# A change to a kernel

A Trainium2 kernel in raw Bass. Each change is traced through the code before it is run; then its result is given, and at the end why.

## The inputs

From the reference program:

~~~python
D_MODEL = 1024
BATCH = 1
SEQ = 1024
DEPTH = 2
DEC_BATCH = 1
DEC_SEQ = 512
PAST_LEN = 128
GRID_W = 64
NA_HEADS = 8
NA_HEAD_DIM = 64
NA_WIN_ROWS = 8
NA_WIN_COLS = 16
NA_W = NA_HEADS * NA_HEAD_DIM
CONV_CH = 512
CONV_WIDTH = 31
MLA_HEADS = 8
MLA_NOPE = 64
MLA_ROPE = 32
MLA_V = 64
Q_LORA = 256
KV_LORA = 128
ROPE_THETA = 10000.0
ATTN_BLOCK = 128
MLA_W = MLA_HEADS * MLA_V
FNET_GROUPS = 4
FNET_GROUP_DIM = 128
FNET_W = FNET_GROUPS * FNET_GROUP_DIM
PLE_DIM = 256
EPS = 1e-6
N_EVEN = (DEPTH + 1) // 2
N_ODD = DEPTH // 2
EVEN_SPLITS = (NA_W, NA_W, NA_W, NA_W, CONV_CH, CONV_CH, CONV_CH)
ODD_SPLITS = (Q_LORA, KV_LORA, MLA_ROPE, MLA_W, FNET_W, FNET_W)
EVEN_IN = sum(EVEN_SPLITS)
ODD_IN = sum(ODD_SPLITS)
kernel_name = "hybrid_natten_conformer_mla_fnet_encoder"
_drawn_inputs = setup_inputs
def setup_inputs(seed: int = 0) -> dict:
    key = jax.random.key(seed)
    ks = jax.random.split(key, 24)
    f32 = jnp.float32
    def nrm(k, shape, fan_in):
        return jax.random.normal(k, shape, f32) * (fan_in ** -0.5)
    def gain(k, shape):
        return 1.0 + 0.02 * jax.random.normal(k, shape, f32)
    return {
        "x_prompt": jax.random.normal(ks[0], (BATCH, SEQ, D_MODEL), f32),
        "x_sample": jax.random.normal(ks[1], (DEC_BATCH, DEC_SEQ, D_MODEL), f32),
        "p_prompt": jax.random.normal(ks[2], (DEPTH, BATCH, SEQ, PLE_DIM), f32),
        "p_sample": jax.random.normal(ks[3], (DEPTH, DEC_BATCH, DEC_SEQ, PLE_DIM), f32),
        "g_pre": gain(ks[4], (DEPTH, D_MODEL)),
        "g_post": gain(ks[5], (DEPTH, D_MODEL)),
        "w_ple": nrm(ks[6], (DEPTH, PLE_DIM, D_MODEL), PLE_DIM),
        "w_ple_gate": nrm(ks[7], (DEPTH, D_MODEL, D_MODEL), D_MODEL),
        "w_in_e": nrm(ks[8], (N_EVEN, D_MODEL, EVEN_IN), D_MODEL),
        "rpb": 0.1 * jax.random.normal(ks[9], (N_EVEN, NA_HEADS, 2 * NA_WIN_ROWS - 1, 2 * NA_WIN_COLS - 1), f32),
        "dw_w": nrm(ks[10], (N_EVEN, CONV_WIDTH, CONV_CH), CONV_WIDTH),
        "dw_b": 0.02 * jax.random.normal(ks[11], (N_EVEN, CONV_CH), f32),
        "cln_g": gain(ks[12], (N_EVEN, CONV_CH)),
        "cln_b": 0.02 * jax.random.normal(ks[13], (N_EVEN, CONV_CH), f32),
        "w_out_e": nrm(ks[14], (N_EVEN, NA_W + CONV_CH, D_MODEL), NA_W + CONV_CH),
        "w_in_o": nrm(ks[15], (N_ODD, D_MODEL, ODD_IN), D_MODEL),
        "q_norm_g": gain(ks[16], (N_ODD, Q_LORA)),
        "kv_norm_g": gain(ks[17], (N_ODD, KV_LORA)),
        "w_uq": nrm(ks[18], (N_ODD, Q_LORA, MLA_HEADS * (MLA_NOPE + MLA_ROPE)), Q_LORA),
        "w_ukv": nrm(ks[19], (N_ODD, KV_LORA, MLA_HEADS * (MLA_NOPE + MLA_V)), KV_LORA),
        "w_out_o": nrm(ks[20], (N_ODD, MLA_W + FNET_W, D_MODEL), MLA_W + FNET_W),
    }
def setup_inputs(seed=0):
    import zlib
    import numpy as np
    out = dict(_drawn_inputs(seed))
    spreads = {}
    factors = {'g_post': 2.951,
     'rpb': 3.265,
     'cln_g': 3.467,
     'cln_b': 3.714,
     'q_norm_g': 8.0,
     'kv_norm_g': 8.0}
    for name, (base, spread) in spreads.items():
        noise = np.random.default_rng([zlib.crc32(name.encode()), seed]).standard_normal(out[name].shape)
        drawn = base * np.exp(spread * noise) if base else spread * noise
        out[name] = __import__('jax').numpy.asarray(drawn.astype(out[name].dtype))
    for name, factor in factors.items():
        out[name] = (out[name] * factor).astype(out[name].dtype)
    return out
~~~

## The kernel

This version passes the check below. Parts that the changes do not touch are left out, as marked.

~~~python
import math
from contextlib import ExitStack
import concourse.bass as bass
from concourse import mybir
import numpy as np
F32 = mybir.dt.float32
F32R = mybir.dt.float32r
ALU = mybir.AluOpType
ACT = mybir.ActivationFunctionType
AX = mybir.AxisListType
P = 128
D = 1024
SEQS = (1024, 512)
TOK = sum(SEQS)
NT = TOK // P
NB = TOK // 512
# ... lines 17 to 19 left out
DH = 64
# ... lines 21 to 38 left out
class Ctx:
# ... lines 40 to 49 left out
    def end(self):
# ... lines 51 to 81 left out
    def region(self, start):
        return Region(self.nc, start)
    def sb(self, name, shape, dt=F32):
        return self.stack.enter_context(self.nc.sbuf_tensor(name, shape, dt))
# ... lines 86 to 92 left out
        self.nc, self.at = nc, start
    def sb(self, name, shape, dt=F32):
        off = -(-self.at // 32) * 32
        self.at = off + 4 * math.prod(shape[1:])
        return self.nc.alloc_sbuf_tensor_at(name, list(shape), dt, offset=off)
# ... lines 98 to 146 left out
def project(g, pe, name, fm, order, psum, unit0, free, done, banks=8, width=HALF, step=None):
# ... lines 148 to 168 left out
def in_even(g, na, os):
    nc = g.nc
    names = ["u0", "u1", "q", "v", "k", "ga", "gb"]
    sb = g.region(g.after_rows).sb
# ... lines 173 to 208 left out
    stats, pooled, yrow, y_tanhed, urow, cln_ready, mixed = [
# ... lines 210 to 339 left out
    def _(pool):
        def mix(j):
            u = GB + j
            pool.wait_ge(urow, j + 1)
            pool.wait_ge(ev_dve, by_dve[u + 1])
            at = stage[:, slot[u] % 4]
            pool.tensor_tensor(at, at, yb[j % 3], ALU.mult).then_inc(mixed, 1)
# ... lines 347 to 573 left out
class Pipeline:
# ... lines 575 to 581 left out
    def give(self, eng, *names):
        for n in names:
            if self.CREDIT[n]:
                eng.sem_inc(self[n], self.CREDIT[n])
# ... lines 586 to 623 left out
NA_QPOS = [4 * b + cb for b, cb in NA_TILE]
# ... lines 625 to 672 left out
def natten(g, even, rows, os):
    nc = g.nc
    with ExitStack() as st:
        region = g.region(g.base)
        sb = lambda name, shape, dt=F32: region.sb("na_" + name, shape, dt)
# ... lines 678 to 686 left out
        S = sb("s", [P, 3, 384])
        PT = [sb("pt_hi", [P, 2, 6, P], F32R), sb("pt_lo", [P, 2, 6, P], F32R)]
# ... lines 689 to 703 left out
        scored, minned, exped, turned = sem("scored"), sem("minned"), sem("exped"), sem("turned")
        hi, lo, weighed, copied, back, inverted, normed = [sem(n) for n in ("hi", "lo", "weighed", "copied", "back", "inverted", "normed")]
# ... lines 706 to 890 left out
        def _(dve):
# ... lines 892 to 908 left out
            def norm(u):
# ... lines 910 to 919 left out
                t0, t1 = NA_QPOS[2 * i], NA_QPOS[2 * i + 1]
# ... lines 921 to 940 left out
        region = g.region(OP_ROWS)
        self.inb = region.sb(f"op{l}_in", [P, 2, 4, HALF])
        self.end = region.at
        before = len(g.sems)
# ... lines 945 to 986 left out
        at = g.region(g.after_rows).sb
        self.p = [at(pre + "p_hi", [P, 2, PLE], F32R), at(pre + "p_lo", [P, 2, PLE], F32R)]
        at = g.region(OP_ROWS + 28672).sb
        second = [at(pre + "w_ple_hi1", [P, 2 * HALF], F32R), at(pre + "w_ple_lo1", [P, 2 * HALF], F32R)]
        at = g.region(PLE_AT).sb
# ... lines 992 to 1023 left out
def out_proj(g, l, rows, ple):
# ... lines 1025 to 1027 left out
    with ExitStack() as st:
        inb, rows_in, side_in, hi, lo = rows.inb, rows.rows_in, rows.side_in, rows.hi, rows.lo
        mix = g.region(rows.end).sb(pre + "mix", [P, 2, HALF])
        region = g.region(rows.end + 8 * D)
        sb = lambda name, shape, dt=F32: region.sb(pre + name, shape, dt)
# ... lines 1033 to 1038 left out
        gpost_in, mixed = sem("gpost_in"), sem("mixed")
# ... lines 1040 to 1069 left out
        def _(sp):
            def load(t):
                s = t % 2
                if t >= 2:
                    sp.wait_ge(mixed, t - 1)
                sp.dma_start(inb[:, s, 0], tiles_of(g.attn[l], t)).then_inc(rows_in[s], 16)
                if l == 1 or t >= 2:
                    rows.load_gate(sp, t)
# ... lines 1078 to 1273 left out
def gate(g, l, ple, od, os, spent):
# ... lines 1275 to 1277 left out
    with ExitStack() as st:
        region = g.region(OP_ROWS)
        sb = lambda name, shape, dt=F32: region.sb(pre + name, shape, dt)
# ... lines 1281 to 1294 left out
        h_rows, turned, copied = sem("h_rows"), sem("turned"), sem("copied")
# ... lines 1296 to 1302 left out
        def turn_h(pe, v):
            pe.wait_ge(h_rows, 2 * (v + 1))
            if v >= 2:
                pe.wait_ge(copied, v - 1)
# ... lines 1307 to 1309 left out
        def _(sp):
# ... lines 1311 to 1315 left out
            def load(u):
                c, t, s = u // NT, u % NT, u % 3
                if u >= 3:
                    sp.wait_ge(x2_rows, 2 * (u - 2))
                cols = slice(c * HALF, (c + 1) * HALF)
                sp.dma_start(x1[:, s], tiles_of(g.x1, t)[:, cols]).then_inc(rows_in[s], 16)
                if u >= 2:
                    ple.load_rows(sp, u)
# ... lines 1324 to 1385 left out
        def _(act):
            for done in g.x1_out:
                act.wait_ge(*done)
            for u in range(U + 3):
                if u == 1:
                    g.split_x1(act, NT - 1)
                if u < U:
# ... lines 1393 to 1397 left out
                    act.activation(th[:, u % 2], ps[:, u % 2], ACT.Tanh, scale=0.5).then_inc(tanhed, 1)
# ... lines 1399 to 1405 left out
                if 0 <= u - U + 4 < FIRST_ENTRIES:
# ... lines 1407 to 1410 left out
                    act.wait_ge(copied, e + 1)
                    od.high(act, e)
        @g.cur.vector
        def _(dve):
            def h_row(t):
# ... lines 1416 to 1422 left out
                dve.scalar_tensor_tensor(h[:, t % 2, 0:HALF], h[:, t % 2, 0:HALF], r, gpre[:, 0:HALF], ALU.mult, ALU.mult).then_inc(h_rows, 1)
                dve.scalar_tensor_tensor(h[:, t % 2, HALF:D], x2[:, u % 3], r, gpre[:, HALF:D], ALU.mult, ALU.mult).then_inc(h_rows, 1)
            for u in range(U + 3):
                if u < U:
# ... lines 1427 to 1434 left out
                    dve.scalar_tensor_tensor(x2[:, s], th[:, u % 2], 1.0, ps_p[:, u % 2], ALU.add, ALU.mult).then_inc(x2_rows, 1)
                    dve.wait_ge(x2_rows, 2 * u + 1)
                    dve.scalar_tensor_tensor(x2[:, s], x2[:, s], 0.5, x1[:, s], ALU.mult, ALU.add).then_inc(x2_rows, 1)
# ... lines 1438 to 1496 left out
HTOK = HT * P
# ... lines 1498 to 1502 left out
class Latents:
    def __init__(self, g):
        self.L = [g.region(g.base + 30720 * i).sb(f"la_{n}_part", [P, 3, TOK], F32R) for i, n in enumerate(("hi", "lo"))]
        self.kr = g.region(g.base + 151552).sb("la_kr", [P, 3, P])
        self.done = g.sem("la_done")
# ... lines 1508 to 1510 left out
        at = lambda off, name, *shape, dt=F32: g.region(g.base + off).sb("io_" + name, [P, *shape], dt)
# ... lines 1512 to 1514 left out
        self.S = {"S2": at(73728, "s2", 4, HTOK), "S4": at(86016, "s4", 4, HTOK), "S3": at(98304, "s3", 4, HTOK)}
# ... lines 1516 to 1556 left out
class OddSums:
# ... lines 1558 to 1561 left out
    def load(self, sp, s, w_ready):
        group, k = divmod(s, 4)
        sp.wait_ge(self.g.w_ready, w_ready)
        if s:
            sp.wait_ge(self.stored, 16 * s)
        for c in range(2):
            src = self.g.wall[WALL.index(ODD_PAIRS[group][c])].rearrange("p (r c) -> p r c", r=2)[:, :, k * HALF:(k + 1) * HALF]
            sp.dma_start(self.g.raw_tiles[:, c:c + 3:2], src).then_inc(self.raw_in, 16)
# ... lines 1570 to 1589 left out
def in_odd(g, od):
# ... lines 1591 to 1600 left out
    copied, taken, tanhed, gated, squared, pooled, latent_ops = (
        sem("copied"), sem("taken"), sem("tanhed"), sem("gated"), sem("squared"), sem("pooled"), sem("latent_ops"))
    consts_in, turned, hi, kr_copied = sem("consts_in"), sem("turned"), sem("lat_hi"), sem("kr_copied")
    sums = {n: sem("sum_" + n) for n in ("S1", "S2", "S3", "S4")}
# ... lines 1605 to 1639 left out
    def dest(o):
# ... lines 1641 to 1647 left out
        t0 = half * HTOK + 512 * chunk
# ... lines 1649 to 1725 left out
    def _(pool):
# ... lines 1727 to 1736 left out
        for N in range(ODD_UNITS):
            group, i, j, _ = unit(N)
            if N == block_unit(4):
                pool.wait_ge(mm_done, N)
                pool.wait_ge(copied, HT)
# ... lines 1742 to 1753 left out
    def _(act):
        def squares(o):
            t = lat_tile(o)
            for i, (a, b) in enumerate(((0, NQ), (NQ, R0))):
# ... lines 1758 to 1760 left out
                act.activation(junk[:, a:b], stage[:, o % 4, a:b], ACT.Square, scale=(b - a) ** -0.5,
                               accum_out=ss[:, t, i:i + 1]).then_inc(squared, 1)
        def tanh(o):
# ... lines 1764 to 1766 left out
            act.activation(th[:, i % 2, 0:x.shape[-1]], x, ACT.Tanh, scale=0.5).then_inc(tanhed, 1)
        def high(t):
            act.wait_ge(turned, t + 1)
            act.wait_ge(od.lo, ODD_G1 + (1 if t < HT else 5) * HT)
            for k in range(3):
                act.activation(la.L[0][:, k, t * P:(t + 1) * P], ps_t[:, t % 2, k * P:(k + 1) * P], ACT.Copy,
                               scale=latg[:, k:k + 1]).then_inc(hi, 1)
        def wait_entry(e):
            if e < ODD_G1:
# ... lines 1776 to 1778 left out
                else:
                    act.wait_ge(sums["S2" if name == "A22" else name], j + 1)
        for N in range(ODD_UNITS + 1):
# ... lines 1782 to 1794 left out
            def entries():
                for e in entries_at.get(N, ()):
                    if e == FIRST_ENTRIES:
                        act.wait_ge(*g.h_turned)
                        for done in g.x2_out:
                            act.wait_ge(*done)
# ... lines 1801 to 1814 left out
            if unit(N)[1] == 0:
                act.wait_ge(mm_done, N + 1)
                act.copy(od.u[:, unit(N)[3]], product(N)).then_inc(copied, 1)
# ... lines 1818 to 1820 left out
    def _(dve):
# ... lines 1822 to 1824 left out
        def sum_s2(j):
            dve.wait_ge(sums["S3"], j + 1)
            dve.tensor_tensor(od.block("S2", j), od.block("A22", j), od.block("S3", j), ALU.subtract).then_inc(sums["S2"], 1)
# ... lines 1828 to 1830 left out
        def sum_s4(j):
            dve.wait_ge(sums["S2"], j + 1)
            dve.tensor_tensor(od.block("S4", j), od.block("A12", j), od.block("S2", j), ALU.subtract).then_inc(sums["S4"], 1)
        def consume(N):
# ... lines 1835 to 1843 left out
            if i == 1:
                dve.wait_ge(copied, HT * (group > 0) + x + 1)
# ... lines 1846 to 1858 left out
        def latent(o):
# ... lines 1860 to 1865 left out
            dve.tensor_tensor(tmp[:, 0], x[:, R0:R0 + ROPE], rope[:, t, 0:ROPE], ALU.mult).then_inc(latent_ops, 1)
            dve.tensor_tensor(tmp[:, 1], x[:, R0 + ROPE:R0 + 2 * ROPE], rope[:, t, ROPE:], ALU.mult).then_inc(latent_ops, 1)
            dve.wait_ge(pooled, 2 * (t + 1))
            dve.tensor_scalar(x[:, 0:NQ], x[:, 0:NQ], ss[:, t, 0:1], None, ALU.mult).then_inc(latent_ops, 1)
            dve.tensor_scalar(x[:, NQ:R0], x[:, NQ:R0], ss[:, t, 1:2], None, ALU.mult).then_inc(latent_ops, 1)
            dve.wait_ge(latent_ops, LAT * t + 2)
            dve.tensor_tensor(x[:, R0 + DH:LATS], tmp[:, 0], tmp[:, 1], ALU.add).then_inc(latent_ops, 1)
        def low(t):
            at = lambda part, k: la.L[part][:, k, t * P:(t + 1) * P]
            dve.wait_ge(hi, 3 * (t + 1))
            for k in range(3):
                dve.scalar_tensor_tensor(at(1, k), ps_t[:, t % 2, k * P:(k + 1) * P], latg[:, k:k + 1], at(0, k).bitcast(F32),
                                         ALU.mult, ALU.subtract).then_inc(lo, 1)
# ... lines 1879 to 1881 left out
        for N in range(ODD_UNITS + 2):
# ... lines 1883 to 1889 left out
            if N >= 1:
                for o in outs_of(N - 1) if N - 1 < ODD_UNITS else ():
                    if is_gate(o):
                        i, x = gate_number(o), at_stage(o)
                        dve.wait_ge(tanhed, i + 1)
                        dve.scalar_tensor_tensor(x, th[:, i % 2, 0:x.shape[-1]], 1.0, x, ALU.add, ALU.mult).then_inc(gated, 1)
# ... lines 1896 to 1910 left out
    def _(pe):
# ... lines 1912 to 1922 left out
        def bank_free(N):
# ... lines 1924 to 1927 left out
            elif unit(N - 6)[1] == 0:
                pe.wait_ge(copied, first_rows.index(N - 6) + 1)
# ... lines 1930 to 1960 left out
class Operands:
    LOADS, PREPS = 48, 6
    def __init__(self, g):
        region = g.region(g.base)
        sb = lambda name, shape, dt=F32: region.sb("ml_" + name, shape, dt)
# ... lines 1966 to 1971 left out
        self.prepped = g.sem("ml_prepped")
        self.end = region.at
# ... lines 1974 to 1976 left out
    def load(self, g, sp, h, cols):
        sp.dma_start(self.xq[:], g.qs[h]).then_inc(self.loaded, 16)
        sp.dma_start(self.xk[0:DH, :], g.kn[h]).then_inc(self.loaded, 16)
        sp.dma_start(self.xv[:], g.vv.rearrange("(t p) c -> p t c", p=P)[:, :, cols]).then_inc(self.loaded, 16)
    def prep(self, g, pool, h, s):
        zeros = g.zero[:, 0:1].broadcast_to([P, TOK])
        pool.wait_ge(self.loaded, h * self.LOADS + self.LOADS)
        pool.tensor_tensor(self.Q[0][:, s], self.xq[:], zeros, ALU.add).then_inc(self.prepped, 1)
        pool.tensor_tensor(self.K[0][:, s], self.xk[:], zeros, ALU.add).then_inc(self.prepped, 1)
        pool.tensor_tensor(self.V[:, s, :, 0:DH], self.xv[:], g.zero3, ALU.add).then_inc(self.prepped, 1)
        pool.wait_ge(self.prepped, h * self.PREPS + 3)
        pool.tensor_tensor(self.Q[1][:, s], self.xq[:], self.Q[0][:, s].bitcast(F32), ALU.subtract).then_inc(self.prepped, 1)
        pool.tensor_tensor(self.K[1][:, s], self.xk[:], self.K[0][:, s].bitcast(F32), ALU.subtract).then_inc(self.prepped, 1)
        pool.tensor_tensor(self.V[:, s, :, DH:P], self.xv[:], self.V[:, s, :, 0:DH].bitcast(F32), ALU.subtract).then_inc(self.prepped, 1)
class FirstScores:
    TILES = 2
    def __init__(self, g, ml):
        self.ml = ml
        region = g.region(ml.end)
        sb = lambda name, shape, dt=F32: region.sb("mla_" + name, shape, dt)
        self.S = sb("s", [P, 2, 2 * HALF])
# ... lines 1998 to 2001 left out
        self.pl = Pipeline(g, "mla", minned=0, exped=2)
    def products(self, pe, bank, t, s):
        for half in range(KEYS[t][1] // 4):
            k0 = KEYS[t][0] * P + half * 512
            for a, m in THREE:
                mm = pe.matmul(bank[:, half * 512:(half + 1) * 512], self.ml.Q[a][:, s, t * P:(t + 1) * P],
                               self.ml.K[m][:, s, k0:k0 + 512], start=a + m == 0, stop=a == 1)
        mm.then_inc(self.pl["scored"], 1)
    def reduce(self, dve, bank, j):
        dve.tensor_reduce(self.mins[:, j % 3:j % 3 + 1], bank[:, 0:KEYS[j % NT][1] * P], AX.X, ALU.min).then_inc(self.pl["minned"], 1)
    def exponents(self, act, bank, j):
        w = KEYS[j % NT][1] * P
        act.activation(self.S[:, j % 2, 0:w], bank[:, 0:w], ACT.Exp, bias=self.mins[:, j % 3:j % 3 + 1], scale=-1.0,
                       accum_out=self.sums[:, j % NT // 2, j % 2:j % 2 + 1]).then_inc(self.pl["exped"], 1)
def latent_fnet(g, la, ml, fs):
    nc = g.nc
    st = ExitStack()
    at = g.region(ml.end).sb
# ... lines 2020 to 2022 left out
    at = g.region(g.base + 114048).sb
    f, EO = at("fn_f", [P, 2, TOK]), at("fn_eo", [P, 4, 2, TOK // 2])
    end = g.base + 150912
    yh = g.region(end).sb("fn_y_half", [P, 2, P], F32R)
    dft_ch = g.region(end + 1536).sb("fn_dft_ch", [P, 2 * P])
    at = g.region(end + 2560).sb
    falt, fsum, mid = at("fn_falt", [P, 4, 2]), at("fn_alternating", [P, 4, 2, 2]), at("fn_mid", [P, 4, 2])
    gd = g.region(g.base + 126336).sb("fn_gate", [P, 2, TOK])
    a_sb = g.region(g.base + 120192).sb("fn_a", [P, 2, HALF])
    alt_raw = g.region(ml.end + 6144).sb("fn_alt_raw", [P, HALF])
# ... lines 2033 to 2039 stand in the diff
    ps = st.enter_context(nc.psum_tensor("la_ps", [P, 4, HALF], F32))
    ps_a, ps_b = ps[:, 0:2], ps[:, 2:4]
    L = la.L
# ... lines 2043 to 2048 left out
    a_mm, b_mm, half_mm, a_copied, half_copied, unfolded = (
        sem("a_mm"), sem("b_mm"), sem("half_mm"), sem("a_copied"), sem("half_copied"), sem("unfolded"))
    mixed, out = sem("mixed"), [sem("out0"), sem("out1")]
    NGR, NB_TILES = 4, NT // NB
    FOLDS, ROUNDS = 9, NT // 4
    LOW_ROW = 32
# ... lines 2055 to 2060 stand in the diff
    NG_UP = len(groups)
    n_act = [3 * sum(x[0] != "q" for x in groups[:i]) for i in range(NG_UP + 1)]
    n_dve = [3 * sum(x[0] == "q" for x in groups[:i]) for i in range(NG_UP + 1)]
    FIRST = 13
# ... lines 2065 to 2070 left out
    def _(sp):
        def load(c):
            if c >= 2:
                sp.wait_ge(folded, FOLDS * (c - 1))
            sp.dma_start(f[:, c % 2], g.f[c]).then_inc(f_in[c % 2], 16)
        def load_gate(c):
# ... lines 2077 to 2080 left out
            sp.dma_start(gd[:, c % 2], g.gate_d[c]).then_inc(gd_in[c % 2], 16)
# ... lines 2082 to 2084 left out
        load(0)
        sp.dma_start(dft_ch[:], g.c_dft_ch).then_inc(consts_in, 16)
        load(1)
        for n in quarters("dft")[:2]:
            load_quarter(g, sp, n)
        for i, (kind, n) in enumerate(groups):
# ... lines 2091 to 2100 left out
            if i in (4, 8):
                load(i // 4 + 1)
# ... lines 2103 to 2111 left out
        ml.load_rope(g, sp)
        ml.load(g, sp, 0, slice(0, DH))
        load_gate(1)
        for c in range(NGR):
            for i, (t0, n) in enumerate(SEQ):
                sp.wait_ge(mixed, 2 * c + i + 1)
# ... lines 2118 to 2125 stand in the diff
        for n in quarters("dft"):
            low_quarter(g, pool, n)
        pool.wait_ge(ml.rope_loaded, 32)
        ml.prep(g, pool, 0, 0)
    @g.cur.vector
    def _(dve):
        def fold(c):
# ... lines 2133 to 2138 left out
            for t0, n in SEQ:
                for i, op in enumerate((ALU.add, ALU.subtract)):
                    dve.tensor_tensor(EO[:, c, i, t0 // 2 + 1:t0 // 2 + n // 2], x[:, t0 + 1:t0 + n // 2],
                                      x[:, t0 + n - 1:t0 + n // 2:-1], op).then_inc(folded, 1)
            for i, (t0, n) in enumerate(SEQ):
                dve.tensor_reduce(fsum[:, c, i], x[:, t0:t0 + n].rearrange("p (s two) -> p two s", two=2), AX.X, ALU.add).then_inc(folded, 1)
# ... lines 2145 to 2152 left out
        def half_rows_low(c):
            low = slice(LOW_ROW, LOW_ROW + 1)
            dve.wait_ge(yh_hi, 2 * (c + 1))
            for i, (t0, n) in enumerate(SEQ):
                dve.scalar_tensor_tensor(yh[low, i], ps_yh[low, i * P:(i + 1) * P], 0.5 * (n * P) ** -0.5, yh[low, i].bitcast(F32),
                                         ALU.mult, ALU.subtract).then_inc(yh_lo, 1)
        def unfold(c, i):
            t0, n = SEQ[i]
# ... lines 2161 to 2168 stand in the diff
        def mix(c, i):
            t0, n = SEQ[i]
# ... lines 2171 to 2177 stand in the diff
            if i == FIRST:
                low(0, 0)
# ... lines 2180 to 2185 stand in the diff
                for j in range(3):
                    u = 3 * i + j
                    cols = slice(j * 512, (j + 1) * 512)
                    dve.wait_ge(mm_done, u + 1)
# ... lines 2190 to 2204 stand in the diff
                    fs.reduce(dve, first_bank(i), i)
# ... lines 2206 to 2211 stand in the diff
    def _(act):
        def high(c, r):
            i = ROUNDS * c + r
            act.wait_ge(y_mm, i + c + 1)
# ... lines 2216 to 2218 left out
        def half_rows(c):
            act.wait_ge(y_mm, (ROUNDS + 1) * (c + 1))
            if c:
                act.wait_ge(a_mm, 2 * c)
            for i, (t0, n) in enumerate(SEQ):
                act.activation(yh[:, i], ps_yh[:, i * P:(i + 1) * P], ACT.Copy, scale=0.5 * (n * P) ** -0.5).then_inc(yh_hi, 1)
        def middle(c, i):
            t0, n = SEQ[i]
            w, m = 2 * c + i, n // 2
            if w == 0:
                act.wait_ge(folded, FOLDS * NGR)
            act.wait_ge(a_mm, w + 1)
            if w >= 2:
# ... lines 2232 to 2240 stand in the diff
            if i == FIRST:
                high(0, 0)
# ... lines 2243 to 2248 stand in the diff
                for j in range(3):
                    u = 3 * i + j
                    act.wait_ge(mm_done, u + 1)
                    act.activation(stage[i % NS][:, j * 512:(j + 1) * 512], ps[:, u % 4], ACT.Copy,
# ... lines 2253 to 2259 stand in the diff
            if c + 1 < NGR:
                for r in range(ROUNDS):
                    if r == 2:
                        middle(c, 0)
                    high(c + 1, r)
# ... lines 2265 to 2270 stand in the diff
                fs.exponents(act, first_bank(0), 0)
                middle(c, 0)
                middle(c, 1)
                act.wait_ge(fs.pl["minned"], 2)
                fs.exponents(act, first_bank(1), 1)
    @g.cur.tensor
    def _(pe):
# ... lines 2278 to 2289 left out
        def half_channels(c):
            if c:
                pe.wait_ge(yh_lo, 2 * c)
            for i in range(2):
                mm = pe.matmul(ps_yh[:, i * P:(i + 1) * P], mid[:, c, i:i + 1].broadcast_to([P, P]), dft_ch[:, 0:P], start=True, stop=True)
            mm.then_inc(y_mm, 1)
        def tokens(c, i, e):
            t0, n = SEQ[i]
# ... lines 2298 to 2303 left out
            k0 = t0 // 2 // P
            dst, done = ((ps_a, a_mm), (ps_b, b_mm))[e]
# ... lines 2306 to 2320 left out
            mm.then_inc(done, 1)
        pe.wait_ge(g.cleared, 1)
        wait_pair(g, pe, "up")
        for i, (kind, n) in enumerate(groups):
            if i == FIRST:
                pe.wait_ge(*g.in_odd_taken)
                pe.wait_ge(odd_zero, 1)
                pe.wait_ge(consts_in, 16)
                channels(0, 0)
# ... lines 2330 to 2335 stand in the diff
                if u < 3:
                    pe.wait_ge(la.done, 3 * (u + 1) * NB_TILES)
                if u < 2:
                    pe.wait_ge(*g.in_odd_banks[u])
# ... lines 2340 to 2347 left out
                    elif kind == "k":
                        terms.append((w_at(g, "up", a, 2048 + n * P, P), L[m][:, 2, cols]))
                    else:
                        terms += [(w_at(g, "up", a, k * 1024 + n * P, P), L[m][:, k, cols]) for k in range(2)]
# ... lines 2352 to 2358 stand in the diff
            if more:
                channels(c + 1, 0)
                channels(c + 1, 1)
            pe.wait_ge(y_lo, ROUNDS * (c + 1))
            pe.wait_ge(yh_lo, 2 * (c + 1))
            if not more:
                pe.wait_ge(ml.prepped, ml.PREPS)
                fs.products(pe, first_bank(0), 0, 0)
            if c:
                pe.wait_ge(half_copied, 2 * c)
            pe.matmul(ps_half[:, 0:2], dft_ch[:, 0:P], falt[:, c], start=True, stop=True).then_inc(half_mm, 1)
# ... lines 2370 to 2374 left out
            if more:
                half_channels(c + 1)
            else:
                pe.wait_ge(half_copied, 2 * NGR)
                fs.products(pe, first_bank(1), 1, 0)
            tokens(c, 1, 1)
    st.close()
def mla(g, ml, fs, bl, wb):
    nc = g.nc
    with ExitStack() as st:
        S, PT, pv_sb, out, mins, sums, rinv, fold, pl = fs.S, fs.PT, fs.pv, fs.out, fs.mins, fs.sums, fs.rinv, fs.fold, fs.pl
        ps_s = st.enter_context(nc.psum_tensor("mla_ps_s", [P, 2, 2 * HALF], F32))
# ... lines 2387 to 2392 stand in the diff
        LAST_STEPS = (-3, -2, -1, 0, 1, 2, 3)
        W_HIGH = {NT * h + (LAST_STEPS if h == HEADS - 1 else STEPS)[i]: p for h, c in CHUNKS.items() for i, p in enumerate(c)}
        g.attn_rows = out
        g.wait_attn = lambda eng, q: pl.wait(eng, "normed", (HEADS - 1) * NG + q)
        act_copy, pe_back, dve_invert, dve_norm = attention_tail(g, pl, ps_pv, ps_back, pv_sb, sums, rinv, fold, fold_in)
        nb = sum(ML_BATCHES)
        def bat(j):
            return nb * (j // NT) + sum(ML_BATCHES[:j % NT])
# ... lines 2401 to 2408 stand in the diff
                sp.wait_ge(ml.prepped, h * ml.PREPS)
                ml.load(g, sp, h, slice(h * DH, (h + 1) * DH))
                for p in CHUNKS.get(h - 1, []):
                    wb.store(sp, p)
# ... lines 2413 to 2417 left out
            for w in range(4):
                if w == 1:
                    pl.wait(sp, "weighed", (HEADS - 1) * NG)
                    for done in g.fnet_out:
                        sp.wait_ge(*done)
                    for half in range(2):
                        bl.load_side(sp, half)
                for x in range(4):
                    wb.load(sp, w, x % 2, x // 2)
        @g.cur.gpsimd
        def _(pool):
            def prepare(h):
                pl.wait(pool, "weighed", (h - 1) * NG)
                ml.prep(g, pool, h, h % 2)
            for h in range(1, HEADS):
                if h < HEADS - 1:
                    prepare(h)
                if h in (1, 5):
                    wb.sum(pool, h // 5)
                for i, p in enumerate(CHUNKS.get(h, [])):
                    if h == HEADS - 2 and i == 4:
# ... lines 2439 to 2441 left out
        def _(pe):
            pl.give(pe, "turned", "weighed", "back")
            pe.wait_ge(*g.fnet_half)
            def scores(h, j):
                t, s = j % NT, j // NT
                if t == 0:
                    pe.wait_ge(ml.prepped, h * ml.PREPS + (s + 1) * ml.PREPS)
                pl.wait(pe, "exped", h * NT + (j - 1))
                fs.products(pe, ps_s[:, j % 2], t, s)
            def turn(h, j, b):
                if b == 0:
                    pl.wait(pe, "exped", h * NT + (j + 1))
                q = bat(j) + b
                pl.wait(pe, "lo", h * nb + (q - 1))
                for i in range(4):
                    tr = pe.transpose(ps_t[:, q % 2, i * P:(i + 1) * P], S[:, j % 2, (4 * b + i) * P:(4 * b + i + 1) * P], g.ident[:])
                tr.then_inc(pl["turned"], 1)
            def weigh(h, q, half):
                if half == 0:
                    pl.wait(pe, "lo", h * nb + bat(2 * q + 2))
                    pl.wait(pe, "copied", h * NG + q)
                k0, n = KEYS[2 * q % NT]
                for c in range(half * n // 2, (half + 1) * n // 2):
                    for part in range(2):
                        mm = pe.matmul(ps_pv[:, 0:256], ml.V[:, q // NG % 2, k0 + c], PT[part][:, q % 2, c],
                                       start=c + part == 0, stop=c + part == n)
                if half:
                    mm.then_inc(pl["weighed"], 1)
            def body(h, steps, live):
                for step in steps:
                    if live(step) and not (isinstance(h, int) and h == 0 and step < fs.TILES):
# ... lines 2473 to 2477 left out
                    if live(step - 2) and ML_BATCHES[(step - 2) % NT] == 2:
                        turn(h, step - 2, 1)
                    if step % 2 and live(step - 7):
                        pe_back(pe, h * NG, (step - 7) // 2)
# ... lines 2482 to 2488 stand in the diff
            def hi(h, j):
                if j % 2 == 0:
                    pl.wait(act, "weighed", h * NG + (j // 2 - 1))
                for b in range(ML_BATCHES[j % NT]):
                    q = bat(j) + b
                    pl.wait(act, "turned", h * nb + (q + 1))
# ... lines 2495 to 2500 stand in the diff
                if step % 2 and 0 <= step - 5 < LAST:
                    act_copy(act, 0, (step - 5) // 2)
                if fs.TILES <= step < LAST:
# ... lines 2504 to 2506 left out
                if step == LAST + 4:
                    act.wait_ge(ml.prepped, HEADS * ml.PREPS)
# ... lines 2509 to 2511 left out
        def _(dve):
            pl.give(dve, "lo", "normed")
            def minimum(h, j):
                pl.wait(dve, "scored", h * NT + (j + 1))
                fs.reduce(dve, ps_s[:, j % 2], j)
            def lo(h, j):
                for b in range(ML_BATCHES[j % NT]):
                    q = bat(j) + b
                    pl.wait(dve, "hi", h * nb + (q + 1))
                    at = lambda part: PT[part][:, j // 2 % 2, 4 * b:4 * b + 4, j % 2 * P:(j % 2 + 1) * P]
                    dve.tensor_tensor(at(1), ps_t[:, q % 2].rearrange("p (c k) -> p c k", k=P), at(0).bitcast(F32),
                                      ALU.subtract).then_inc(pl["lo"], 1)
            def body(h, steps, live):
                for step in steps:
                    if live(step) and not (isinstance(h, int) and h == 0 and step < fs.TILES):
                        minimum(h, step)
                    if step % 2 == 0 and live(step - 8):
                        q = (step - 8) // 2
                        dst = out[:, 2 * (q % NG):2 * (q % NG) + 2, bass.ds(h * DH + q // NG * DH, DH)]
                        if isinstance(h, int) and h == 0 and q == 0:
                            for done in g.fnet_out:
                                dve.wait_ge(*done)
# ... lines 2534 to 2542 left out
        g.end()
OUT_BLOCKS = ("B11", "T3", "B21", "T2", "T1", "B22", "T4")
GATE_BLOCKS = ("B11", "B21", "T4", "T2", "T3", "T1", "B22")
OUT_ROWS = ("A11", "S3", "A12", "S2", "S1", "S4", "A22")
GATE_ROWS = ("A11", "A12", "A22", "S2", "S3", "S1", "S4")
# ... lines 2548 to 2550 left out
class Blocks:
    def __init__(self, g):
        self.g = g
        self.ring = g.region(g.base).sb("bl_ring", [P, RING, 2, 4, P], F32R)
        at = lambda off, name, *shape, dt=F32: g.region(g.base + off).sb("bl_" + name, [P, *shape], dt)
# ... lines 2556 to 2558 left out
        self.mix = at(89088 + 8192, "mix", 2, HALF)
# ... lines 2560 to 2564 left out
        self.w = [[at(off + 4096 * i, f"w_ple{c}{i}", 2 * HALF, dt=F32R) for i in range(2)] for c, off in enumerate((140288, 113664))]
        self.p = [at(148480 + 2048 * i, f"p{i}", 2, PLE, dt=F32R) for i in range(2)]
        sem = lambda n: g.sem("bl_" + n)
        self.side_in, self.main_copied, self.copied = [sem("side_in0"), sem("side_in1")], sem("main_copied"), sem("copied")
        self.hi, self.lo, self.mm = sem("hi"), sem("lo"), sem("mm")
        self.sums = {n: sem("sum_" + n) for n in ("S1", "S2", "S3", "S4")}
    def load_side(self, sp, half):
        cols = slice(half * HT * P, (half + 1) * HT * P)
# ... lines 2573 to 2581 left out
    def source(self, N):
        m, j, name = self.name(N)
        if name == "S2":
            return self.s2(m, j)
        return self.row(*{"A11": (0, 0), "S3": (0, 0), "A12": (0, 1), "S4": (0, 1), "S1": (1, 0), "A22": (1, 1)}[name], j)
    def wait_rows(self, eng, m, half, k, j):
        if m:
            eng.wait_ge(self.copied, half * HT + j + 1)
# ... lines 2590 to 2615 left out
    def sum_s2(self, eng, m, j):
# ... lines 2617 to 2620 left out
        eng.tensor_tensor(self.s2(m, j), self.row(1, 1, j), self.row(0, 0, j), ALU.subtract).then_inc(self.sums["S2"], 1)
# ... lines 2622 to 2625 left out
    def sum_s4(self, eng, m, j):
        eng.wait_ge(self.lo, self.entry(m, "A12", j) + 1)
        eng.wait_ge(self.sums["S2"], HT * m + j + 1)
        eng.tensor_tensor(self.row(0, 1, j), self.row(0, 1, j), self.s2(m, j), ALU.subtract).then_inc(self.sums["S4"], 1)
class WeightBlocks:
# ... lines 2631 to 2677 left out
    def store(self, sp, p):
        m, b, q, name = self.piece(p)
        cols = slice(q * QCOLS, (q + 1) * QCOLS)
# ... lines 2681 to 2688 left out
    def at(self, w, part, k=None):
# ... lines 2690 to 2692 left out
    def load(self, sp, w, part, q):
        cols = slice(q * QCOLS, (q + 1) * QCOLS)
        sp.dma_start(self.at(w, part).bitcast(F32)[:, cols], self.g.blocks[w // 7, w % 7, part, :, cols]).then_inc(self.loaded[w], 16)
def wide(ap):
    return ap.rearrange("p (k c) -> p k c", c=P)
def out_and_gate(g, bl, wb):
# ... lines 2699 to 2701 left out
    with ExitStack() as st:
# ... lines 2703 to 2707 left out
        gate_in, mixed, main_turned = [sem("gate_in0"), sem("gate_in1")], sem("mixed"), sem("main_turned")
# ... lines 2709 to 2728 left out
        x1_at = {s: t for t, s in enumerate(X1_STEP)}
# ... lines 2730 to 2734 left out
        def _(sp):
            def load_gate(t):
                if t >= 2:
                    sp.wait_ge(mixed, t - 1)
# ... lines 2739 to 2753 left out
            def load(e):
                s, (t, c) = e % 3, UNITS[e]
                if e >= 3:
                    sp.wait_ge(x2_rows, 2 * (e - 2))
                sp.wait_ge(x1_stored[t % 3], 16 * (t // 3 + 1))
                sp.dma_start(bl.x1[:, s], tiles_of(g.x1, t)[:, c * HALF:(c + 1) * HALF]).then_inc(rows_in[s], 16)
# ... lines 2760 to 2766 left out
            for N in range(N_ALL):
                if 2 <= N - 3 < NT:
                    load_gate(N - 3)
                if N == 17:
                    sp.wait_ge(mixed, NT)
# ... lines 2772 to 2784 left out
                if N in (44, 45, 46):
                    load(N - 44)
# ... lines 2787 to 2791 left out
                if e is not None:
                    if e + 2 < E:
                        load_embedding(e + 2)
                    if 3 <= e + 2 < E:
                        load(e + 2)
# ... lines 2797 to 2806 left out
        def _(pool):
# ... lines 2808 to 2818 left out
            for t in range(NT):
# ... lines 2820 to 2823 left out
                pool.tensor_tensor(bl.mix[:, t % 2], g.attn_rows[:, t], bl.gate_rows[:, t % 2], ALU.mult).then_inc(mixed, 1)
# ... lines 2825 to 2840 left out
        def _(act):
# ... lines 2842 to 2844 left out
            def copy_rows(t):
                act.wait_ge(turned, t + 1)
                act.copy(bl.raw[:, :, :, t * P:(t + 1) * P].rearrange("p k e c -> p e k c"),
                         turned_at(t).rearrange("p (e k c) -> p e k c", e=2, c=P)).then_inc(bl.copied, 1)
# ... lines 2849 to 2854 left out
            def tanh(e):
# ... lines 2856 to 2858 left out
                act.activation(bl.th[:, e % 2], bl.G[:, e % 2], ACT.Tanh, scale=0.5).then_inc(tanhed, 1)
# ... lines 2860 to 2887 left out
        def _(dve):
# ... lines 2889 to 2918 left out
            def x1_row(t):
# ... lines 2920 to 2924 left out
                dve.scalar_tensor_tensor(left, left, r, wide(bl.gpost[:, 0:HALF]), ALU.mult, ALU.mult).then_inc(x1_rows, 1)
                dve.scalar_tensor_tensor(right, right, r, wide(bl.gpost[:, HALF:D]), ALU.mult, ALU.mult).then_inc(x1_rows, 1)
# ... lines 2927 to 2931 left out
            def consume_gate(n):
# ... lines 2933 to 2940 left out
                elif i == 4:
                    dve.wait_ge(gate_taken, gate_count(3, j))
                    dve.wait_ge(bl.lo, bl.entry(1, "S2", j) + 1)
# ... lines 2944 to 2954 left out
            def row(e):
# ... lines 2956 to 2962 left out
                dve.scalar_tensor_tensor(x2, bl.th[:, e % 2], 1.0, ps_e[:, e % 2], ALU.add, ALU.mult).then_inc(x2_rows, 1)
                dve.wait_ge(x2_rows, 2 * e + 1)
                dve.scalar_tensor_tensor(x2, x2, 0.5, bl.x1[:, s], ALU.mult, ALU.add).then_inc(x2_rows, 1)
# ... lines 2966 to 2992 left out
        def _(pe):
# ... lines 2994 to 3018 left out
            def turn_main(t):
                pe.wait_ge(mixed, t + 1)
                if t >= 2:
                    pe.wait_ge(bl.main_copied, t - 1)
                rows_turned(pe, bl.mix[:, t % 2], ps_t[:, t % 2], g.ident[:], 4).then_inc(main_turned, 1)
            def turn_x1(t):
                pe.wait_ge(x1_rows, 4 * (t + 1))
                if t >= HT:
                    pe.wait_ge(bl.copied, t)
                elif t >= 2:
                    pe.wait_ge(bl.copied, t - 1)
# ... lines 3030 to 3032 left out
            def embedding(e):
                c = UNITS[e][1]
                if e < 2:
                    pe.wait_ge(bl.copied, HT - 1)
# ... lines 3037 to 3054 left out
def build(nc, io, phases=99):
    with ExitStack() as stack:
# ... lines 3057 to 3081 left out
        region = g.region(g.base)
# ... lines 3083 to 3095 left out
        def odd_layer():
            la = in_odd(g, od)
            ml = Operands(g)
            fs = FirstScores(g, ml)
# ... lines 3100 to 3106 left out
def lay_out(inputs):
# ... lines 3108 to 3116 left out
    cq, ckv, kr, gc, fi, gd = np.split(wo, [256, 384, 416, 928, 1440], axis=1)
# ... lines 3118 to 3194 left out
~~~

## The check

Each version is built for the chip and then run in the instruction-level simulator with its race detector on. The run must end, and the outputs must be finite and agree with the reference within bounds. A version can fail by a data race, a semaphore race, a deadlock, NaN or inf, wrong values, a read of memory that it has not written, or a refusal by the build. The simulator fills memory that was never written with NaN and refuses most reads of bytes that still belong to an earlier tile.

## Change 1, to the kernel above

~~~diff
--- before.py
+++ after.py
@@ -2033,7 +2033,7 @@
     alt = g.region(ml.end + 6144).sb("fn_alt", [P, HALF], F32R)
     halves = lambda ap: ap.rearrange("p (r e k) -> p r e k", e=2, k=P)
     Y = [[halves(ml.Q[i][:, 1]) for i in range(2)], [halves(ml.K[1 - i][:, 1]) for i in range(2)]]
-    S = g.region(ml.end - 4 * TOK).sb("fn_s", [P, TOK])
+    S2 = [g.region(at).sb(f"fn_s{i}", [P, TOK]) for i, at in enumerate((ml.end - 4 * TOK, ml.end + 8192))]
     ps_fn = st.enter_context(nc.psum_tensor("fn_ps", [P, 4, HALF], F32))
     ps_y, ps_yh, ps_half = ps_fn[:, 0:2], ps_fn[:, 2], ps_fn[:, 3]
     first_bank = lambda j: ps_fn[:, 2 * j:2 * j + 2].rearrange("p a c -> p (a c)")
@@ -2055,6 +2055,7 @@
     SEQ = [(0, SEQS[0]), (SEQS[0], SEQS[1])]
     g.fnet_half = (half_copied, 2 * NGR)
     g.fnet_mm = (b_mm, 2 * NGR)
+    g.fnet_unfolded = (mixed, 2 * (NGR - 1))
     g.fnet_out = [(s, 32 * NGR // 2) for s in out]
     groups = [x for i in range(4) for x in (("k", i), ("q", 2 * i), ("q", 2 * i + 1), ("v", i))]
     groups[1:4] = [("v", 0), ("q", 0), ("q", 1)]
@@ -2118,8 +2119,9 @@
                 sp.dma_start(g.dmix[c, :, t0:t0 + n], gd[:, c % 2, t0:t0 + n]).then_inc(out[c % 2], 16)
             if c + 2 < NGR:
                 load_gate(c + 2)
-        for done in g.fnet_out:
-            sp.wait_ge(*done)
+            if c == 2:
+                sp.wait_ge(ml.prepped, ml.PREPS)
+                ml.load(g, sp, 1, slice(DH, 2 * DH))
     @g.cur.gpsimd
     def _(pool):
         pool.wait_ge(*g.in_odd_mm)
@@ -2161,8 +2163,9 @@
             w, m = 2 * c + i, n // 2
             dve.wait_ge(a_copied, w + 1)
             dve.wait_ge(b_mm, w + 1)
-            if i == 0 and c:
-                dve.wait_ge(mixed, 2 * c)
+            S = S2[(c + 1) % 2]
+            if i == 0 and c >= 2:
+                dve.wait_ge(mixed, 2 * (c - 1))
             dve.tensor_tensor(S[:, t0:t0 + m], a_sb[:, w % 2, 0:m], ps_b[:, w % 2, 0:m], ALU.add).then_inc(unfolded, 1)
             dve.tensor_tensor(S[:, t0 + m + 1:t0 + n], a_sb[:, w % 2, m - 1:0:-1], ps_b[:, w % 2, m - 1:0:-1],
                               ALU.subtract).then_inc(unfolded, 1)
@@ -2171,7 +2174,7 @@
             dve.wait_ge(gd_in[c % 2], 16 * (c // 2 + 1))
             dve.wait_ge(unfolded, 4 * c + 2 * i + 2)
             dve.wait_ge(half_copied, 2 * c + i + 1)
-            dve.tensor_tensor(gd[:, c % 2, t0:t0 + n], S[:, t0:t0 + n], gd[:, c % 2, t0:t0 + n], ALU.mult).then_inc(mixed, 1)
+            dve.tensor_tensor(gd[:, c % 2, t0:t0 + n], S2[(c + 1) % 2][:, t0:t0 + n], gd[:, c % 2, t0:t0 + n], ALU.mult).then_inc(mixed, 1)
         dve.wait_ge(g.cleared, 1)
         dve.wait_ge(scale_in, 16)
         for i, (kind, n) in enumerate(groups):
@@ -2180,6 +2183,7 @@
                 low(0, 1)
             if i == FIRST + 1:
                 low(0, 2)
+                half_rows_low(0)
             if kind == "q":
                 if i >= NS:
                     dve.wait_ge(stored[i % NS], 16 * (i // NS))
@@ -2190,15 +2194,14 @@
                     dve.tensor_tensor(stage[i % NS][:, cols], ps[:, u % 4], qscale[:, cols], ALU.mult).then_inc(by_dve, 1)
             if i in (3, 6, 10, 14):
                 fold(i // 4)
-        half_rows_low(0)
         for c in range(NGR):
             for r in range(ROUNDS):
-                if r == 2 and c:
-                    mix(c - 1, 0)
-                    mix(c - 1, 1)
                 if c + 1 < NGR:
                     low(c + 1, r)
             last = c + 1 == NGR
+            if last:
+                mix(c - 1, 0)
+                mix(c - 1, 1)
             for i in range(2):
                 if last:
                     dve.wait_ge(fs.pl["scored"], i + 1)
@@ -2206,6 +2209,9 @@
                 unfold(c, i)
                 if i == 0 and not last:
                     half_rows_low(c + 1)
+            if c and not last:
+                mix(c - 1, 0)
+                mix(c - 1, 1)
         mix(NGR - 1, 0)
         mix(NGR - 1, 1)
     @g.cur.scalar
@@ -2232,9 +2238,9 @@
                 act.wait_ge(unfolded, 2 * (w - 1))
             act.copy(a_sb[:, w % 2, 0:m], ps_a[:, w % 2, 0:m]).then_inc(a_copied, 1)
             act.wait_ge(half_mm, c + 1)
-            if i == 0 and c:
-                act.wait_ge(mixed, 2 * c)
-            act.activation(S[:, t0 + m:t0 + m + 1], ps_half[:, i:i + 1], ACT.Copy, scale=0.5 * (n * P) ** -0.5).then_inc(half_copied, 1)
+            if i == 0 and c >= 2:
+                act.wait_ge(mixed, 2 * (c - 1))
+            act.activation(S2[(c + 1) % 2][:, t0 + m:t0 + m + 1], ps_half[:, i:i + 1], ACT.Copy, scale=0.5 * (n * P) ** -0.5).then_inc(half_copied, 1)
         act.wait_ge(g.cleared, 1)
         act.wait_ge(*g.in_odd_mm)
         for i, (kind, n) in enumerate(groups):
@@ -2243,6 +2249,7 @@
                 high(0, 1)
             if i == FIRST + 1:
                 high(0, 2)
+                half_rows(0)
             if kind != "q":
                 if i >= NS:
                     act.wait_ge(stored[i % NS], 16 * (i // NS))
@@ -2253,7 +2260,6 @@
                                    scale=0.5 if kind == "v" else 1.0).then_inc(by_act, 1)
             for x in {4: (0, 1), 7: (2,), 8: (3,)}.get(i, ()):
                 high_quarter(g, act, quarters("dft")[x])
-        half_rows(0)
         act.wait_ge(alt_in, 16)
         act.copy(alt[:], alt_raw[:]).then_inc(alt_ready, 1)
         for c in range(NGR):
@@ -2265,6 +2271,7 @@
                 middle(c, 1)
                 half_rows(c + 1)
             else:
+                fs.pl.give(act, "copied", "exped")
                 for i in range(NS):
                     act.wait_ge(stored[i], 16 * len(range(i, NG_UP, NS)))
                 act.wait_ge(fs.pl["minned"], 1)
@@ -2330,6 +2337,7 @@
                 channels(0, 1)
             if i == FIRST + 1:
                 channels(0, 2)
+                half_channels(0)
             for j in range(3):
                 u = 3 * i + j
                 cols = slice(j * 512, (j + 1) * 512)
@@ -2352,7 +2360,6 @@
                 for x, (lhs, rhs) in enumerate(terms):
                     mm = pe.matmul(ps[:, u % 4], lhs, rhs, start=x == 0, stop=x == len(terms) - 1)
                 mm.then_inc(mm_done, 1)
-        half_channels(0)
         wait_pair(g, pe, "dft")
         for c in range(NGR):
             more = c + 1 < NGR
@@ -2387,6 +2394,7 @@
         ps_t = st.enter_context(nc.psum_tensor("mla_ps_t", [P, 2, HALF], F32))
         ps_pv = st.enter_context(nc.psum_tensor("mla_ps_pv", [P, HALF], F32))
         ps_back = st.enter_context(nc.psum_tensor("mla_ps_back", [P, HALF], F32))
+        unfolded_taken = g.fnet_unfolded
         fold_in = g.sem("mla_fold_in")
         CHUNKS = {2: range(5), 3: range(5, 10), 4: range(10, 14), 6: range(14, 21), 7: range(21, 28)}
         STEPS = (-3, -2, -1, 0, 3, 4, 5)
@@ -2401,8 +2409,6 @@
         @g.block("mla").sync
         def _(sp):
             sp.dma_start(fold[:], g.c_fold).then_inc(fold_in, 16)
-            sp.wait_ge(ml.prepped, ml.PREPS)
-            ml.load(g, sp, 1, slice(DH, 2 * DH))
             sp.wait_ge(*g.fnet_mm)
             wb.load_raw(sp, 0)
             for h in range(2, HEADS):
@@ -2482,7 +2488,6 @@
             pair_loop(pe, body)
         @g.cur.scalar
         def _(act):
-            pl.give(act, "copied", "exped")
             def exp(h, j):
                 pl.wait(act, "minned", h * NT + (j + 1))
                 fs.exponents(act, ps_s[:, j % 2], j)
@@ -2495,6 +2500,7 @@
                     act.copy(PT[0][:, j // 2 % 2, 4 * b:4 * b + 4, j % 2 * P:(j % 2 + 1) * P],
                              ps_t[:, q % 2].rearrange("p (c k) -> p c k", k=P)).then_inc(pl["hi"], 1)
             LAST = HEADS * NT
+            act.wait_ge(*unfolded_taken)
             for step in range(LAST + DRAIN):
                 if 0 <= step - 2 < LAST:
                     hi(0, step - 2)
~~~

### Trace

1. The hunks in order.
- `S` becomes `S2[0]` at `ml.end - 4*TOK` and `S2[1]` at `ml.end + 8192`, 6144 bytes each per partition.
- New `g.fnet_unfolded = (mixed, 6)`.
- SP in `latent_fnet` loses its closing `fnet_out` waits and gains, at c == 2, `prepped >= 6` and the head-1 `ml.load` into `xq`, `xk`, `xv`.
- DVE `unfold` and `mix` use `S2[(c+1)%2]`; the wait becomes `mixed >= 2(c-1)` for c >= 2.
- DVE `half_rows_low(0)` moves to group 14; `mix(c-1, ·)` moves after the unfolds, or before them on the last trip.
- ACT `middle` gets the same slot and wait; `half_rows(0)` moves to group 14; `give(copied, exped)` moves into the last trip.
- PE `half_channels(0)` moves to group 14, reading `mid[:, 0]` and writing `ps_yh`.
- `mla` SP loses the head-1 load. `mla` ACT loses `give` and gains `mixed >= 6`.

2. Slots of `S2`. Trips c = 0 and 2 use `S2[1]`; c = 1 and 3 use `S2[0]`, the old place of `S`. The new DVE order is: unfold(0), unfold(1), mix(0), unfold(2), mix(1), mix(2), reduce and unfold(3), mix(3).

3. Does `unfold(2, 0)` overwrite `S2[1]` before mix(0) has read it? It waits `mixed >= 2`, which both mix(0) instructions supply. `unfold(3, 0)` waits `mixed >= 4`, reached after mix(1). ACT `middle` carries the same two waits before its single-column write. Only DVE increments `mixed`, in the order c = 0..3, so the SP wait `mixed >= 2c+i+1` still names the right product.

4. Can these waits form a cycle? `middle(2, 0)` needs mix(0), which needs `unfolded >= 4` and `half_copied >= 2` from trip 0 and `gd_in[0] >= 16` from `load_gate(0)`; mix(0) is issued after unfold(1, 1), which needs `middle(1, 1)`, issued earlier on ACT. `middle(3, 0)` needs mix(1), issued after unfold(2, 1), which needs `middle(2, 1)`, issued earlier on ACT. mix(2) needs `gd_in[0] >= 32`, from `load_gate(2)`, which SP issues after the trip-0 stores. No loop closes.

5. What lies under `S2[1]`, bytes `ml.end + 8192` to `ml.end + 14336`? `alt` is `[P, HALF]` fp32r, 2048 bytes from 6144, ending exactly at 8192. In `FirstScores`, `fs.S` is `[P, 2, 1024]` fp32, 8192 bytes from `ml.end`, so the next tensor (the lines for `PT`, `mins`, `sums` are left out) starts at 8192. `PT` is the likely occupant. Its first writer is `hi(0, 0)` on ACT in `mla`, which now follows `act.wait_ge(*unfolded_taken)`, `mixed >= 6`. That value is reached after mix(2, 1), the last read of `S2[1]`. DVE writes `PT[1]` after `pl["hi"]`, hence later still.

6. Does the up-projection `stage` also lie there? It is allocated from `ml.end` in lines left out, and each stage holds 1536 columns, 6144 bytes. With two or more stages, bytes 8192 onward fall in stage 1, which ACT and DVE fill and SP stores by DMA, signalled by `stored`. The printed `alt_raw` at 6144 sits in the same range, and its load must wait for the stage, in SP lines left out. ACT waits `alt_in` before its c loop, so `middle(0, 0)` follows that load, and DVE `unfold(0, 0)` follows through `a_copied`. Which `stored` counts that load waits for is not printed. With three stages `S2[1]` also reaches into stage 2 (12288 to 14336). The only printed wait on all `stored[i]` is on ACT at c = 3, after the first writes of `S2[1]` at c = 0. This suspicion is not decided by printed lines.

7. The head-1 load. `prep(0)` reads `xq`, `xk`, `xv`, and `prepped >= 6` covers all six reads. The old `S` at `ml.end - 6144` is the tail of the `Operands` region. Does the load overwrite `S2[0]`? `xq` and `xk` are `[P, TOK]` fp32, 6144 bytes each; `xv` is `[P, 12, 64]`, 3072 bytes. In the passing version head 0 was loaded into these three while `S` was live on every trip, so `S` cannot be any of them. It fits a slot of `V`, 12 × 128 × 4 = 6144 bytes, slot 1. That slot is written by `prep(1)` on Pool, not by the load.

8. That moves the question to Pool. `prepare(1)` waits `weighed` with count 0, that is `weighed >= 7` with the credit that PE gives, then `loaded >= 1*48 + 48 = 96`, then writes `Q[·][:, 1]`, `K[·][:, 1]`, `V[:, 1]`. In `latent_fnet`, `Y` is built from `ml.Q[i][:, 1]` and `ml.K[1-i][:, 1]`, and `S2[0]` aliases the tail. `mla` carries cross-phase waits (`fnet_half`, `fnet_mm`, `fnet_out`), and semaphores alone order the two phases. Before the change the head-1 load came after SP's `fnet_out` waits, both `out` semaphores at 64, which follow every mix and therefore every use of `Y` and `S`. `loaded >= 96` carried that order to Pool.

9. The order after the change. The load is issued at c == 2 after `mixed >= 6` and `prepped >= 6`. mix(2, 1) is issued on DVE before unfold(3, ·). So `loaded` can reach 96 while trip 3 is open. For c = 3 the two parts are `Y[0][1]`, in `Q[1][:, 1]`, and `Y[1][1]`, in `K[0][:, 1]`, read by PE in `tokens(3, ·, ·)`. On PE these follow `fs.products` on the last trip, and `tokens(c, 1, 1)` is the final call. `mixed >= 6` implies only `b_mm >= 6`, the end of trip 2. Pool's first printed write to `K[0][:, 1]` waits on nothing that follows `b_mm` 7 or 8. The printed Pool code in `mla` begins with `prepare(1)`, with no wait on `fnet_mm` or `fnet_out`. Pool's write of K slot 1 is unordered against PE's reads of `Y[1][1]`. If `S2[0]` is V slot 1, Pool's V write is also unordered against unfold(3) and mix(3). The Trainium skill, Trainium Architecture — The Big Picture, states that engines synchronise only through semaphores. This is a race by construction.

10. Is `loaded >= 96` ambiguous? The head-1 DMAs are issued after `prepped >= 6`, which follows `loaded >= 48`, so the two batches never overlap.

11. The moved `half_channels(0)`. It reads `mid[:, 0]`, written in `fold(0)` at group 3; `channels(0, 0)` at group 13 precedes it, with its waits left out. `half_rows(0)` waits `y_mm >= 5`. With ROUNDS = 3, `channels(0, 0..2)` and `half_channels(0)` give 4, and `(ROUNDS+1)*(0+1)` is 4, not 5; the wait is met at group 14. The order of `y_mm` increments is unchanged. ACT no longer passes `mm_done` waits of groups 14 and 15 first, and `ps_yh` is bank 2 of `ps_fn`, apart from `ps`.

12. The moved `give`. The credit of 2 on `exped` now precedes the two `exponents` increments. The total at entry to `mla` is 4 either way, and the first PE waits on `exped` come in `mla`.

13. Weighing. The removed `fnet_out` waits were the only printed order between Pool's `prep(1)` and trip 3's use of K slot 1 and the region tail. That missing order holds on every schedule. The stage overlap of step 6 is a possible earlier race of the same class. The forecast is a data race.

Verdict before the run: it fails with a data race (chance of passing: 12 in 100).

### Result

The version failed with a data race.

~~~text
RaceCondition: Single-core race (core 0)
WRITE(ml_k_hi_13259) without proper synchronization with prior op READ(ml_k_hi_13259) which is PE instruction #6324, but this WRITE is only synchronized with PE instructions through #6312.
Prior Instruction I-14302 :  PE Matmult out=[dt.float32@la_ps_set+1024:[[2048, 128], [1, 512]]] in=[dt.float32r@w_hi_part_51_set+7680:[[8192, 128], [1, 512]], dt.float32r@ml_k_hi_13259_set+2432:[[3072, 128], [1, 128]]] start_tensor_calc=False stop_tensor_calc=True tile_size=(128, 128) tile_position=(0, 0)  update:S[fn_b_mm]++1
Current Instruction I-14529 :  PL TensorTensor out=[dt.float32r@ml_k_hi_13259_set+1536:[[3072, 128], [1, 1536]]] in=[dt.float32@ml_xk_13255_set:[[1536, 128], [1, 1536]], dt.float32@zero_set:[[1, 128], [0, 1536]]] op=AluOpType.add  update:S[ml_prepped]++1
~~~

## Trying a fix

Step 9 found it: Pool's `ml_k_hi` slot 1 write (I-14529) is synchronized only through PE #6312, not #6324, the `fn_b_mm` matmul. `prepare(1)` needs `g.fnet_out`, which also covers the region tail; `load_raw(sp, 0)` lost the same wait, so both regain it.

~~~diff
--- before.py
+++ after.py
@@ -2411,4 +2411,6 @@
             sp.dma_start(fold[:], g.c_fold).then_inc(fold_in, 16)
             sp.wait_ge(*g.fnet_mm)
+            for done in g.fnet_out:
+                sp.wait_ge(*done)
             wb.load_raw(sp, 0)
             for h in range(2, HEADS):
@@ -2434,4 +2436,7 @@
         def _(pool):
             def prepare(h):
+                if h == 1:
+                    for done in g.fnet_out:
+                        pool.wait_ge(*done)
                 pl.wait(pool, "weighed", (h - 1) * NG)
                 ml.prep(g, pool, h, h % 2)
~~~

Both `out` counts reach 64 only after all eight mixes; the last follows `b_mm >= 8`, the final PE reads of `Y[1]`, and the last use of `S2[0]`. The head-1 load stays early. The stores that complete `out` wait on neither added wait, so no cycle appears. The remaining risk is a second race behind this one: the early `give`, `PT` over `S2[1]`, or a tensor in left-out lines. The printed waits seem to cover the first two, so a pass is likely. Chance of passing: 85 in 100.

The patched version passed the check.

The run confirms that a wait on `g.fnet_out` before `prep` of head 1 closes the race; the patched version was not run on a chip. It cures the fault but adds order. "needs `g.fnet_out`" is too strong: `mixed >= 8` would do, without the last stores landed. The `load_raw` hunk is not proven, its destination is left out, and it gives up that load's overlap with the stores.

## Why change 1 failed

The rule comes from the message and the Trainium skill, Trainium Architecture — The Big Picture: engines synchronise only through semaphores, so an overwrite by one engine needs a wait chain from the last reads and writes of those bytes on the other engines. Before the change, SP's waits on `mixed` and `fnet_out` stood ahead of the head-1 load, and `loaded >= 96` passed that order to Pool. On a chip Pool could overwrite an operand that TensorE has yet to read, giving wrong values.

The trace in hindsight. Steps 8 and 9 decided it, by the real cause.

Step 11 has two false statements. "waits `y_mm >= 5`": the value is (3+1)·1 = 4, corrected in place. "`mm_done` waits of groups 14 and 15": group 14 is `("q", 7)`, where ACT has no such wait; only group 15 counts. Step 13 is false in calling the `fnet_out` waits "the only printed order": `sp.wait_ge(mixed, 2 * c + i + 1)` reaches 8 at c = 3 and also stood before the old load, so the order is lost by moving the load to `c == 2`.

Left-out lines carried `Y[a][c % 2]` in step 9, whose low part for c = 3, in `K[0][:, 1]`, fits the message, the writer of `mid` in step 11, and `S2[0]` as V slot 1 in step 7. That second race is unreported; if `S2[0]` is V slot 1, the patched version's `fnet_out` waits on Pool close it, since together they follow all eight mixes. The stage overlap of step 6 stands unchanged in the patched version and drew no report there.

To carry over. When a load is moved earlier or trailing waits are removed from a DMA queue, list the later work of that queue and every engine that waits on that load's semaphore, even if it waits on others too. Check that each buffer then written, aliases from the previous phase included, is still ordered after its last readers and writers.
